# A change to a kernel

A Trainium2 kernel in raw Bass. Each change is traced through the code before it is run; then its result is given, and at the end why.

## The inputs

From the reference program:

~~~python
D_MODEL = 2048
BATCH = 1
SEQ = 256
DEPTH = 1
DEC_BATCH = 8
DEC_SEQ = 4
PAST_LEN = 2048
PAGE_SIZE = 128
N_MEM = 256
D_MIX = D_MODEL
D_A = D_MIX // 4
D_B = D_MIX // 4
D_C = D_MIX // 2
CONV_A_WIDTH = 31
S5_GROUP = 16
S5_GROUPS = D_B // S5_GROUP
S5_STATE = 64
SSD_HEAD_DIM = 64
SSD_HEADS = D_C // SSD_HEAD_DIM
SSD_GROUPS = 2
SSD_HPG = SSD_HEADS // SSD_GROUPS
SSD_STATE = 128
SSD_CONV_WIDTH = 4
SSD_CHUNK = 128
D_XBC = D_C + 2 * SSD_GROUPS * SSD_STATE
D_IN = 2 * D_A + D_B + D_C + D_XBC + SSD_HEADS
IN_SPLITS = (D_A, 2 * D_A, 2 * D_A + D_B, 2 * D_A + D_B + D_C, 2 * D_A + D_B + D_C + D_XBC)
XA_HEADS = 4
XA_HEAD_DIM = D_MODEL // XA_HEADS
D_FF = 5504
FFN_CONV_WIDTH = 3
EPS = 1e-6
kernel_name = "hymba_style_conv_s5_ssd_hybrid_step"
~~~

The reference program's inputs, by name, type and shape:

~~~text
x_prompt: float32 [1, 256, 2048]
x_sample: float32 [8, 4, 2048]
mem_prompt: float32 [1, 256, 2048]
cache_mem_k: float32 [1, 8, 256, 4, 512]
cache_mem_v: float32 [1, 8, 256, 4, 512]
state_conv_a: float32 [1, 8, 30, 512]
state_s5_re: float32 [1, 8, 32, 64]
state_s5_im: float32 [1, 8, 32, 64]
state_conv_c: float32 [1, 8, 3, 1536]
state_ssd: float32 [1, 8, 16, 64, 128]
state_ffn_conv: float32 [1, 8, 2, 5504]
norm_mix_w: float32 [1, 2048]
w_in: float32 [1, 2048, 4112]
conv_a_w: float32 [1, 31, 512]
conv_a_b: float32 [1, 512]
ln_a_w: float32 [1, 512]
ln_a_b: float32 [1, 512]
s5_lam_re: float32 [1, 32, 64]
s5_lam_im: float32 [1, 32, 64]
s5_log_dt: float32 [1, 32]
s5_b_re: float32 [1, 32, 64, 16]
s5_b_im: float32 [1, 32, 64, 16]
s5_c_re: float32 [1, 32, 16, 64]
s5_c_im: float32 [1, 32, 16, 64]
s5_d: float32 [1, 512]
s5_glu_w: float32 [1, 512, 512]
s5_glu_b: float32 [1, 512]
conv_c_w: float32 [1, 4, 1536]
conv_c_b: float32 [1, 1536]
ssd_dt_bias: float32 [1, 16]
ssd_a_log: float32 [1, 16]
ssd_d: float32 [1, 16]
ssd_norm_w: float32 [1, 1024]
w_out: float32 [1, 2048, 2048]
norm_xa_w: float32 [1, 2048]
norm_mem_w: float32 [1, 2048]
xa_wq: float32 [1, 2048, 2048]
xa_wk: float32 [1, 2048, 2048]
xa_wv: float32 [1, 2048, 2048]
xa_wo: float32 [1, 2048, 2048]
norm_ffn_w: float32 [1, 2048]
ffn_w_gate: float32 [1, 2048, 5504]
ffn_w_up: float32 [1, 2048, 5504]
ffn_conv_w: float32 [1, 3, 5504]
ffn_conv_b: float32 [1, 5504]
ffn_w_down: float32 [1, 5504, 2048]
final_norm_w: float32 [2048]
~~~

## The kernel

This version passes the check below. Parts that the changes do not touch are left out, as marked.

~~~python
import math
from contextlib import ExitStack
import concourse.bass as bass
from concourse import mybir
F32 = mybir.dt.float32
F32R = mybir.dt.float32r
ALU = mybir.AluOpType
ACT = mybir.ActivationFunctionType
AX = mybir.AxisListType
P = 128
D = 2048
KT = D // P
# ... lines 13 to 28 left out
NH, HP, NST = 16, 64, 128
YT = NH * HP // P
# ... lines 31 to 60 left out
    before = 0
# ... lines 62 to 75 left out
def hymba_step(nc, I, O):
    ctx = ExitStack()
    sems = {}
    def S(name):
        name = PLACE.get(name, (name, 0))[0]
        if name not in sems:
            sems[name] = ctx.enter_context(nc.semaphore(name))
        return sems[name]
    def at(name, count):
        return S(name), count + PLACE.get(name, (name, 0))[1]
    def alloc(stack, name, shape, dt=F32):
        return stack.enter_context(nc.sbuf_tensor(name, shape, dt))
    with ctx:
# ... lines 89 to 110 left out
        raw_lo = alloc(lev, "raw_lo", [P, 4, 1024], F32R)
        lev.close()
        raw = sb("raw", [P, 4, 1024])
# ... lines 114 to 132 left out
        khi = alloc(lev, "khi", [P, 2, 1024], F32R)
# ... lines 134 to 161 left out
        zs = alloc(mixers, "zs", [P, YT, T])
# ... lines 163 to 258 left out
        def cache(c):
            slot = CACHE_SLOT[c]
            return kv[:, slot, :, :] if slot < 3 \
                else raw[:, :, :].rearrange("p a b -> p (a b)").rearrange("p (t d) -> p t d", t=MT)
# ... lines 263 to 283 left out
        NKV = 8 * 8
        NS_B = NA + NKV
# ... lines 286 to 294 left out
        TOKENS_AT, STATES_AT, CB_AT, SSD_AT, SSD_HALF, SSD_STEP, GATE_AT = 1, 6, 9, 12, 3, 6, 60
# ... lines 296 to 302 left out
        def ssd_at(y, first):
            j, r = divmod(y - first, SSD_STEP)
            return j if r == 0 and 0 <= j < YT else None
# ... lines 306 to 310 left out
        def slab_dst(slot, width):
            return raw[:, slot, 0:2 * width].rearrange("p (k n) -> p k n", k=2)
# ... lines 313 to 342 left out
        def _(sp):
# ... lines 344 to 440 left out
            for half in range(2):
                c0 = half * DG * P
                def down(f, j):
                    sp.wait_ge(*at("w_lo", NB_DOWN + half * FT + f - 3))
                    slot = (NB_DOWN + half * FT + j) % 4
                    src = wd[f, :, c0:c0 + DG * P] if isinstance(f, int) \
                        else wd[bass.ds(f, 1), :, c0:c0 + DG * P].rearrange("a p n -> p (a n)")
                    sp.dma_start(raw[:, slot, :], src).then_inc(S(f"raw_loaded{slot}"), 16)
                def four(i):
                    for j in range(4):
                        down(4 * i + j, j)
                loop(sp, FT // 4, four)
                for j in range(FT % 4):
                    down(FT - FT % 4 + j, j)
            for n in range(4):
                for t in range(3):
                    w = P if t < 2 else NS
                    if t == 1:
                        sp.wait_ge(*at("y_read_d", n + 1))
                    else:
                        sp.wait_ge(*at("y_read_a", 2 * n + 1 + t // 2))
                    dst = O["y_prompt"][0, t * P:(t + 1) * P, n * 512:(n + 1) * 512] if t < 2 \
                        else O["y_sample"].rearrange("b l d -> (b l) d")[:, n * 512:(n + 1) * 512]
                    sp.dma_start(dst, yst[0:w, 3 * (n % 2) + t, :]).then_inc(S(f"st_y{n % 2}"), 16)
            for name, n in STORES.items():
                sp.wait_ge(*at(name, 16 * n))
        @block.gpsimd
        def _(pool):
            me = Own(pool, S("pool_step"))
            me.step(pool.memset(ident[:, :], 0.0))
            me.step(pool.memset(ones[:, :], 1.0))
            me.step(pool.memset(negmask[:, :], 0.0))
            me.step(pool.memset(negs[:, :], 0.0))
            me.step(pool.memset(bmask[:, :], 1.0))
            me.step(pool.memset(g4[:, :], 1.0))
            me.step(pool.memset(segmask[:, :], 1.0))
            me.sync()
            me.step(pool.affine_select(out=ident[:, :], in_=ident[:, :], compare_op=ALU.not_equal, fill=1.0,
                                       base=0, pattern=[[-1, P]], channel_multiplier=1))
            me.step(pool.affine_select(out=negmask[:, :], in_=negmask[:, :], compare_op=ALU.is_ge, fill=-1e30,
                                       base=0, pattern=[[1, P]], channel_multiplier=-1))
            vneg = v3(negs[:, :], NL)
            me.step(pool.affine_select(out=vneg, in_=vneg, compare_op=ALU.is_ge, fill=-1e30,
                                       base=0, pattern=[[NL, NB], [1, NL]], channel_multiplier=-1))
            me.step(pool.affine_select(out=g4[:, :], in_=g4[:, :], compare_op=ALU.is_ge, fill=0.0,
                                       base=0, pattern=[[-32, 4]], channel_multiplier=1))
            me.step(pool.memset(segmask[:, 0:1], 0.0))
            me.step(pool.memset(segmask[:, P:P + 1], 0.0))
            me.step(pool.memset(segmask[:, NP:T:NL], 0.0))
            me.sync()
            me.step(pool.affine_select(out=vneg, in_=vneg, compare_op=ALU.is_ge, fill=-1e30,
                                       base=0, pattern=[[-NL, NB], [0, NL]], channel_multiplier=1))
            me.step(pool.affine_select(out=g4[:, :], in_=g4[:, :], compare_op=ALU.is_ge, fill=0.0,
                                       base=15, pattern=[[32, 4]], channel_multiplier=-1))
            pool.memset(bpad[:, :, :, :], 0.0).then_inc(S("consts"), 1)
            pool.memset(ssq[:, :], 0.0).then_inc(S("consts"), 1)
            me.sync()
            pool.wait_ge(*at("consts", 2))
            def squares(ready, tiles=KT):
                for k in range(tiles):
                    pool.wait_ge(*at(ready, k + 1))
                    me.link(pool.tensor_tensor(sqt[:, :], xT[:, k, :], xT[:, k, :], ALU.mult))
                    q = pool.tensor_tensor(ssq[:, :], ssq[:, :], sqt[:, :], ALU.add)
                    if k == tiles - 1:
                        q.then_inc(S("ssq_done"), 1)
                    else:
                        me.link(q)
            for h in range(XH):
                rows_h = bmask[NS * h:NS * (h + 1), :]
                me.link(pool.affine_select(out=rows_h, in_=rows_h, compare_op=ALU.is_ge, fill=0.0,
                                           base=0, pattern=[[-NL, NB]], channel_multiplier=1))
                me.link(pool.affine_select(out=rows_h, in_=rows_h, compare_op=ALU.is_ge, fill=0.0,
                                           base=NL - 1, pattern=[[NL, NB]], channel_multiplier=-1))
            for j in range(SJ):
                pool.wait_ge(*at("s5_scanned", j + 1))
                g_ = gri[:, j % 2, :, :]
                if j >= 1:
                    pool.wait_ge(*at("s5_h", 2 * j))
                pool.tensor_tensor(hAB[:, 0, :, :], g_, tabC[:, j, :].unsqueeze(1).to_broadcast([P, 2, NP]),
                                   ALU.mult).then_inc(S("s5_prod"), 1)
                pool.tensor_tensor(hAB[:, 1, :, :], g_, tabS[:, j, :].unsqueeze(1).to_broadcast([P, 2, NP]),
                                   ALU.mult).then_inc(S("s5_prod"), 1)
            pool.wait_ge(*at("s5_hs", 1))
            for i in range(2):
# ... lines 525 to 531 stand in the diff
                    pool.tensor_tensor(vsplit(dec[:, h, :], 2), vsplit(dec[:, h, :], 2),
                                       cb[:, :, g, :], ALU.mult).then_inc(S("mixed"), 1)
# ... lines 534 to 545 stand in the diff
                me.link(pool.tensor_tensor(hbuf[:, 1, :], zs[:, j, :], zs[:, j, :], ALU.mult))
                q = pool.tensor_tensor(dst[:, :], dst[:, :], hbuf[:, 1, :], ALU.add)
                if j % 4 == 3:
                    q.then_inc(S("gate_sq"), 1)
                    pool.wait_ge(*at("gate_sq", j // 4 + 1))
                else:
                    me.link(q)
            for n, ready in enumerate(("x_out", "x_o", "x_down")):
                if n == 0:
                    pool.wait_ge(*at("gate_mm", 2))
                else:
                    pool.wait_ge(*at("sum_mm", n + 1))
                me.link(pool.memset(ssq[:, :], 0.0))
                if n == 2:
                    def pair(i, mt=GM):
                        for m in range(mt):
                            pool.wait_ge(*at("silu", 4 * i + m + 1))
                            pool.tensor_tensor(cg[:, m, :], cg[:, m, :], rstd[:, :], ALU.mult)\
                                .then_inc(S("gate_n"), 1)
                    loop(pool, FPAIRS, pair)
                    pair(FPAIRS, FTAIL)
                squares(ready, KT if n < 2 else DG)
                if n == 0:
                    pool.wait_ge(*at("q_read", 16))
                    pool.memset(qm[:, KT // 2:KT, :, :], 0.0).then_inc(S("qm_zero"), 1)
                    pool.wait_ge(*at("s_scores", KQ))
                    pool.wait_ge(*at("st_kv", 16 * STORES["st_kv"]))
                    pool.memset(pTm[:, :, :, :], 0.0).then_inc(S("pTm_zero"), 1)
            pool.wait_ge(*at("ssq_done", 3))
            for k in range(DG):
                pool.tensor_scalar(xT[:, k, :], xT[:, k, :], col(C_FIN + k), None, ALU.mult).then_inc(S("xw"), 1)
        @block.tensor
        def _(pe):
            def mm(out, l, r, start=True, stop=True):
                return pe.matmul(out, lhsT=l, rhs=r, start=start, stop=stop)
            pe.wait_ge(*at("consts", 1))
            pe.wait_ge(*at("x_loaded", 48))
            for k in range(KT):
                bk = B[4 + k % 3]
                if k >= 3:
                    pe.wait_ge(*at("s0_turned", k - 2))
                for t in range(2):
                    pe.transpose(bk[:, t * P:(t + 1) * P], xtok[:, t, k * P:(k + 1) * P], ident[:, :])
                if k == KT - 1:
                    pe.wait_ge(*at("mix_loaded", 16))
                    pe.transpose(B[0][:, 0:KT], rows[0:KT, 0, :], ident[0:KT, 0:KT])
                pe.transpose(bk[:, NP:T], xtok[0:NS, 2, k * P:(k + 1) * P], ident[0:NS, 0:NS]).then_inc(S("s0_t"), 1)
            pe.wait_ge(*at("norm_r", 2))
            for t in range(3):
                w = P if t < 2 else NS
                q = mm(B[7][:, t * P:t * P + w], xsum[0:w, 1, t:t + 1].to_broadcast([w, P]), ident[0:w, 0:w])
            q.then_inc(S("sum_mm"), 1)
            def in_group(g, hook):
                for s in range(8):
                    sl = 8 * g + s
                    wait_raw(pe, sl // 4, sl % 4)
                    w = slab_dst(sl % 4, GW)
                    for m in range(GM):
                        if s == 0 and g > 0:
                            pe.wait_ge(*at("in_read", 4 * (g - 1) + m + 1))
                        for kk in range(2):
                            if g == 0 and m == 0:
                                pe.wait_ge(*at("hmix", 2 * s + kk + 1))
                            q = mm(B[m][:, 0:T], w[:, kk, m * P:(m + 1) * P], hT[:, 2 * s + kk, :],
                                   s == 0 and kk == 0, s == 7 and kk == 1)
                        if s == 7:
                            q.then_inc(S("in_acc"), 1)
                    if s < 7:
                        q.then_inc(S("in_slab"), 1)
                    hook(8 * g + s)
            def s5_lhs(i, j):
                r = 32 * (j % 4)
                return bT[r:r + 32, i, j // 4, :], r
            def s5_in(j):
                if j >= 2:
                    pe.wait_ge(*at("s5_turned", 2 * (j - 1)))
                else:
                    pe.wait_ge(*at("s5_bus", 4))
                for i in range(2):
                    l, r = s5_lhs(i, j)
                    q = pe.matmul(B[4 + j % 2][:, i * NP:(i + 1) * NP], lhsT=l, rhs=uT[r:r + 32, j // 4, 0:NP],
                                  start=True, stop=True, tile_position=(r, 0))
                q.then_inc(S("s5_in"), 1)
            def s5_out(j):
                jt, r = j // 4, 32 * (j % 4)
                bk = B[6 + jt % 2]
                if j % 4 == 0 and jt >= 2:
                    pe.wait_ge(*at("s5_yd", jt - 1))
                if j == 0:
                    pe.wait_ge(*at("s5_bus", 4))
# ... lines 636 to 744 left out
                        s5_out(j)
                if x in (GLU_AT, GLU_AT + 1):
                    glu(2 * (x - GLU_AT))
                    glu(2 * (x - GLU_AT) + 1)
                if 0 <= x - EXPORT_AT < 5:
                    export(x - EXPORT_AT)
                if x == CONF_AT:
                    conf_sum("conv_a", va, 6)
                if x == CONF_AT + 2:
                    conf_sum("conf_sq", th, 7)
            for g in range(8):
                in_group(g, hook_in)
            def mem_bank(pair):
                return B[4 + pair if pair < 4 else 6 + pair % 2]
            def turn_mem(pair):
                if pair == 0:
                    pe.wait_ge(*at("memn", 2))
                    pe.wait_ge(*at("ex_read", 10))
                elif pair == 2:
                    pe.wait_ge(*at("conf_read", 1))
                elif pair >= 4:
                    pe.wait_ge(*at("m_lo", 2 * (pair - 1)))
                for k in (2 * pair, 2 * pair + 1):
                    for t in range(MT):
                        q = pe.transpose(mem_bank(pair)[:, (k % 2) * NM + t * P:(k % 2) * NM + (t + 1) * P],
                                         mtok[:, t, k * P:(k + 1) * P], ident[:, :])
                q.then_inc(S("mem_t"), 1)
            for pair in range(4):
                turn_mem(pair)
            def token_columns():
                pe.wait_ge(*at("dt_rows", 1))
                pe.wait_ge(*at("ex_read", 10))
                for q3 in range(3):
                    for c in range(3):
                        w = P if c < 2 else NS
                        q = pe.transpose(B[4][0:w, (q3 * 3 + c) * NH:(q3 * 3 + c + 1) * NH],
                                         dtr[:, q3, c * P:c * P + w], ident[0:NH, 0:NH])
                q = mm(B[4][:, 256:256 + NH], ones[0:NH, :], diag[:, :])
                q.then_inc(S("tok_mm"), 1)
            def token_rows(c):
                w = P if c < 2 else NS
                pe.wait_ge(*at("conv_c", 12))
                for hf in range(2):
                    bk = B[2 + hf]
                    if c == 0:
                        pe.wait_ge(*at("in_read", 32))
                    else:
                        pe.wait_ge(*at("xdt", 2 * (c - 1) + hf + 1))
                    for t in range(4):
                        q = pe.transpose(bk[0:w, t * P:(t + 1) * P], xc[:, 4 * hf + t, c * P:c * P + w], ident[:, :])
                    q.then_inc(S("x_t"), 1)
                bk = B[5]
                if c > 0:
                    pe.wait_ge(*at("btok", c))
                for g in range(2):
                    q = pe.transpose(bk[0:w, g * P:(g + 1) * P], xc[:, 8 + g, c * P:c * P + w], ident[:, :])
                q.then_inc(S("b_t"), 1)
            def c_b():
                for c in range(2):
                    for g in range(2):
                        mm(B[6][:, (2 * c + g) * P:(2 * c + g + 1) * P], xc[:, 8 + g, c * P:(c + 1) * P],
                           xc[:, 10 + g, c * P:(c + 1) * P])
                for g in range(2):
                    q = mm(B[7][0:NS, g * NS:(g + 1) * NS], xc[:, 8 + g, NP:T], xc[:, 10 + g, NP:T])
                q.then_inc(S("cb_mm"), 1)
            def chunk_state(c):
                pe.wait_ge(*at("xds", c + 1))
                pe.wait_ge(*at("btok", 3))
                if c == 0:
                    pe.wait_ge(*at("xdt", 6))
                else:
                    pe.wait_ge(*at("st_read", 2))
                for g in range(2):
                    q = mm(B[2 + g][:, :], btok[:, c, g, :], xds[:, g * 512:(g + 1) * 512])
                q.then_inc(S("st_mm"), 1)
            def final_state():
                pe.wait_ge(*at("st_read", 4))
                for j in range(YT):
                    q = pe.transpose(B[2 + j // 4][:, (j % 4) * P:(j % 4 + 1) * P], xds[:, j * P:(j + 1) * P], ident[:, :])
                q.then_inc(S("st_mm"), 1)
# ... lines 825 to 831 stand in the diff
                        if s == 0 and g > 0:
                            pe.wait_ge(*at("kv_read", 2 * (g - 1) + t + 1))
                        if s == 0 and g == 0:
                            pe.wait_ge(*at("in_read", 28 + t + 1))
                        for kk in range(2):
                            k = 2 * s + kk
                            if g == 0 and t == 0:
                                pe.wait_ge(*at("m_lo", k + 1))
                            xh, xl = mhi[:, k, t * P:(t + 1) * P], mlo[:, k, t * P:(t + 1) * P]
                            mm(B[t][:, :], xh, wh[:, kk, :], k == 0, False)
                            mm(B[t][:, :], xh, wl[:, kk, :], False, False)
                            q = mm(B[t][:, :], xl, wh[:, kk, :], False, k == KT - 1)
                        if s == 7:
                            q.then_inc(S("kv_acc"), 1)
                    if s < 7:
                        q.then_inc(S("kv_slab"), 1)
                    hook(8 * g + s)
            def k_turn(g):
                for i in range(2):
                    pe.wait_ge(*at("kv_read", 2 * g + 2))
                    if i == 0:
                        pe.wait_ge(*at("cb_read", 2) if g == 0 else at("upd_read", (2, 6, 8)[g - 1]))
                    for d in range(2):
                        for t in range(MT):
                            c0 = g * GW + (2 * i + d) * P
                            q = pe.transpose(B[6 + i][:, d * NM + t * P:d * NM + (t + 1) * P],
                                             vtok[:, t, c0:c0 + P], ident[:, :])
                    q.then_inc(S("k_t"), 1)
            def head_bcast(h, n=P):
                return ident[0:NH, h:h + 1].to_broadcast([NH, n])
            def ssd_a(j):
                for h in range(2):
                    if j > 0:
                        pe.wait_ge(*at("seg", 6 * (j - 1) + 3 * h + 3))
                    elif h == 0:
                        pe.wait_ge(*at("st_out", 1))
                    mm(B[2 + h][:, 0:T], head_bcast(2 * j + h), R_CS).then_inc(S("abc"), 1)
                if j > 0:
                    pe.wait_ge(*at("yo_read", j))
                else:
                    pe.wait_ge(*at("tok_read", 3))
                for h in range(2):
                    q = pe.matmul(B[4][HP * h:HP * (h + 1), 0:P + NS], lhsT=head_bcast(2 * j + h, HP),
                                  rhs=R_CS[:, P:T], start=True, stop=True, tile_position=(0, HP * h))
                q.then_inc(S("ebc"), 1)
                pe.wait_ge(*at(f"s0_loaded{j % 2}", 16 * (j // 2 + 1)))
                pe.wait_ge(*at("kT_read", (2, 4, 0, 6, 8)[j]) if j < 5 and j != 2 else at("upd_read", 2 * j))
                for b in range(NB):
                    q = pe.transpose(B[6 + b // 4][:, (b % 4) * P:(b % 4 + 1) * P], s0[:, j % 2, b, :], ident[:, :])
                    if b % 4 == 3:
                        q.then_inc(S("s0_t_mm"), 1)
            def ssd_b(j):
                g = j // 4
                if j > 0:
                    pe.wait_ge(*at("gated", j))
                else:
                    pe.wait_ge(*at("btok", 3))
                for h in range(2):
                    hd = 2 * j + h
                    r = HP * h
                    pe.wait_ge(*at("mixed", 4 * j + 2 * h + 2))
                    for c in range(2):
                        pe.matmul(B[5][r:r + HP, c * P:(c + 1) * P], lhsT=xdt[:, c, hd * HP:(hd + 1) * HP],
                                  rhs=dec[:, h, c * P:(c + 1) * P], start=True, stop=True, tile_position=(0, r))
                    q = pe.matmul(B[5][r:r + HP, NP:T], lhsT=xdt[0:NS, 2, hd * HP:(hd + 1) * HP],
                                  rhs=decs[:, h, :], start=True, stop=True, tile_position=(0, r))
                    q.then_inc(S("y_mm"), 1)
                pe.wait_ge(*at("eb_ready", j + 1))
                pe.wait_ge(*at("s0_T", 2 * j + 2))
                mm(B[4][:, 256:256 + P], pvT[:, j * P:(j + 1) * P], xc[:, 10 + g, P:NP])
                for b in range(NB):
                    q = mm(B[4][:, 384 + NL * b:384 + NL * (b + 1)], s0T[:, b, :],
                           xc[:, 10 + g, NP + NL * b:NP + NL * (b + 1)])
                q.then_inc(S("yo_mm"), 1)
                pe.wait_ge(*at("masked_b", g + 1))
                for i in range(2):
                    q = mm(B[6 + i][:, :], xds[0:NS, j * P:(j + 1) * P],
                           bm[:, 4 * i:4 * i + 4, :].rearrange("p b n -> p (b n)"))
                q.then_inc(S("upd_mm"), 1)
            def gate_sums():
# ... lines 912 to 916 left out
            def hook_kv(y):
# ... lines 918 to 931 left out
                j = ssd_at(y, SSD_AT)
                if j is not None:
# ... lines 934 to 936 left out
                j = ssd_at(y, SSD_AT + SSD_HALF)
                if j is not None:
# ... lines 939 to 947 left out
            def split_group(g, bank0, bank_free, ready, width=GW, between=None):
                for s in range(8):
                    pe.wait_ge(*at("w_lo", 8 * g + (s + 1)))
                    early = isinstance(g, int) and g == G_OUT and s < 2
                    wh, wl = (khi[:, s, :], raw_lo[:, s, :]) if early else (whi[:, s % 2, :], wlo[:, s % 2, :])
# ... lines 953 to 1172 left out
        def _(sc_):
# ... lines 1174 to 1328 left out
            def k_split(y):
                wait_raw(sc_, (NA + y) // 4, y % 4)
                wait_used_A(sc_, NA + y - 2) if y >= 2 else sc_.wait_ge(*at("conv_c_taps", 12))
                a(khi[:, y % 2, :], raw[:, y % 4, :], ACT.Copy).then_inc(S("kw_hi" if y < NKV else "w_hi"), 1)
# ... lines 1333 to 1335 left out
            k_split(0)
# ... lines 1337 to 1364 left out
            def split(g, s, width=GW):
# ... lines 1366 to 1371 left out
                a(whi[:, slot, 0:2 * width], raw[:, s % 4, 0:2 * width], ACT.Copy).then_inc(S("w_hi"), 1)
# ... lines 1373 to 1389 left out
            def ssd_decay(j):
                if 0 < j < YT - 1:
# ... lines 1392 to 1414 left out
            for y in range(NKV):
                k_split(y + 1)
# ... lines 1417 to 1428 left out
                j = ssd_at(y, SSD_AT + 1)
                if j is not None:
                    ssd_decay(j)
                j = ssd_at(y, SSD_AT + 2)
                if j is not None:
                    ssd_states(j)
                j = ssd_at(y, SSD_AT + SSD_HALF + 2)
                if j is not None:
# ... lines 1437 to 1442 left out
            k_split(NKV + 1)
# ... lines 1444 to 1474 left out
            for j in range(YT):
# ... lines 1476 to 1601 left out
            for half in range(2):
                base = half * FT
                def down(f, j, turn):
# ... lines 1605 to 1611 left out
                    a(whi[:, slot, :], raw[:, n % 4, :], ACT.Copy).then_inc(S("w_hi"), 1)
# ... lines 1613 to 1639 left out
        def _(v):
# ... lines 1641 to 1676 left out
            me.link(ts(c(3), c(3), MAGIC, None, ALU.subtract))
# ... lines 1678 to 1707 left out
            me.step(tt(c(23), c(23), c(24), ALU.subtract))
# ... lines 1709 to 1722 left out
            for i, (x, y, op) in enumerate(((0, 1, ALU.subtract), (2, 3, ALU.add))):
# ... lines 1724 to 1771 left out
            for c0, n, w in ((0, 2, P), (NP, NB, NL)):
                seg_ = R_CS[:, c0:c0 + n * w].rearrange("p (a b) -> p a b", b=w)
                q = tt(R_END[:, c0:c0 + n * w].rearrange("p (a b) -> p a b", b=w),
                       seg_[:, :, w - 1:w].to_broadcast([NH, n, w]), seg_, ALU.subtract)
# ... lines 1776 to 1788 left out
            while n < NP:
                er, ei = sc[:, 16, :], sc[:, 17, :]
                step = min(n, 32)
                for o in range(0, n, step):
# ... lines 1793 to 1802 left out
                    me.step(tt(tabC[:, :, n + o:n + o + step], t1, t2, ALU.subtract))
# ... lines 1804 to 1810 left out
                if n < NP:
# ... lines 1812 to 1816 left out
                    me.step(tt(er, a, b_, ALU.subtract))
# ... lines 1818 to 1829 left out
            for l in range(NL):
# ... lines 1831 to 1837 left out
                me.step(tt(ta, ta, tb, ALU.subtract))
# ... lines 1839 to 1849 left out
            def s5_turn_back(j):
# ... lines 1851 to 1855 left out
                tt(hri[:, j % 2, 0, :], hAB[:, 0, 0, :], hAB[:, 1, 1, :], ALU.subtract).then_inc(S("s5_h"), 1)
# ... lines 1857 to 1861 left out
            for j in range(SJ):
# ... lines 1863 to 1873 left out
                me.step(tt(g_[:, 1, :], tAB[:, 0, 1, :], tAB[:, 1, 0, :], ALU.subtract))
# ... lines 1875 to 1894 left out
            def gate_lo(m):
                v.wait_ge(*at("cat_b_hi", m + 1))
                stt(hlo[:, 4 + m, :], hbuf[:, m % 2, :], 0.5, hhi[:, 4 + m, :].bitcast(F32), ALU.mult, ALU.subtract)\
# ... lines 1898 to 1958 left out
            def mem_lo(k):
                v.wait_ge(*at("m_hi", k - k % 2 + 2))
                bk = B[4 + k // 2 if k < 8 else 6 + (k // 2) % 2]
                stt(mlo[:, k, :], bk[:, (k % 2) * NM:(k % 2 + 1) * NM], col(C_MEM + k), mhi[:, k, :].bitcast(F32),
                    ALU.mult, ALU.subtract).then_inc(S("m_lo"), 1)
            def k_split(y):
                v.wait_ge(*at("kw_hi", y + 1) if y < NKV else at("w_hi", y - NKV + 1))
                tt(raw_lo[:, y % 4, :], raw[:, y % 4, :], khi[:, y % 2, :].bitcast(F32), ALU.subtract)\
                    .then_inc(S("kw_lo" if y < NKV else "w_lo"), 1)
# ... lines 1968 to 1970 left out
            k_split(0)
# ... lines 1972 to 1975 left out
            def conf_end(y):
# ... lines 1977 to 1982 left out
                if y == 2:
                    for t in range(4):
                        v.wait_ge(*at("cat_a_hi", t + 1))
                        tt(hlo[:, t, :], va[:, t, :], hhi[:, t, :].bitcast(F32), ALU.subtract)\
# ... lines 1987 to 1990 left out
                v.wait_ge(*at("st_conv_a", 32))
                v.wait_ge(*at("st_conv_c", 96))
                v.wait_ge(*at("tok_mm", 1))
                src = B[4][:, 0:9 * NH].rearrange("p (q c h) -> p q c h", q=3, c=3)
                dst = tokT[:, :, :].rearrange("p (q c) h -> p q c h", q=3)
                v.tensor_copy(dst[:, :, 0:2, :], src[:, :, 0:2, :]).then_inc(S("tok_read"), 1)
                v.tensor_copy(dst[0:NS, :, 2, :], src[0:NS, :, 2, :]).then_inc(S("tok_read"), 1)
                v.tensor_copy(ecl[:, :], B[4][:, 256:256 + NH]).then_inc(S("tok_read"), 1)
                v.wait_ge(*at("tok_read", 3))
            def token_rows(c):
                w = P if c < 2 else NS
                for hf in range(2):
                    v.wait_ge(*at("x_t", 2 * c + hf + 1))
                    tt(v3(xdt[0:w, c, hf * 512:(hf + 1) * 512], HP), v3(B[2 + hf][0:w, :], HP),
                       per_head(0, c, w, 8 * hf, 8), ALU.mult).then_inc(S("xdt"), 1)
                v.wait_ge(*at("b_t", c + 1))
                v.tensor_copy(btok[0:w, c, :, :], v3(B[5][0:w, 0:2 * P], P)).then_inc(S("btok"), 1)
                if c == 2:
                    v.wait_ge(*at("xdt", 6))
                    tt(v3(xds[:, :], HP), v3(xdt[:, 0, :], HP), per_head(2, 0, P), ALU.mult).then_inc(S("xds"), 1)
            def chunk_state(c):
                v.wait_ge(*at("st_mm", c + 1))
                if c == 0:
                    for g in range(2):
                        v.tensor_copy(pvT[:, g * 512:(g + 1) * 512], B[2 + g][:, :]).then_inc(S("st_read"), 1)
                    tt(v3(xds[:, :], HP), v3(xdt[:, 1, :], HP), per_head(2, 1, P), ALU.mult).then_inc(S("xds"), 1)
                else:
                    v.wait_ge(*at("st_read", 2))
                    me.link(tt(v3(xds[:, :], HP), v3(pvT[:, :], HP), ecl[:, :].unsqueeze(2).to_broadcast([P, NH, HP]),
                               ALU.mult))
                    for g in range(2):
                        part = xds[:, g * 512:(g + 1) * 512]
                        tt(part, B[2 + g][:, :], part, ALU.add).then_inc(S("st_read"), 1)
            def final_state():
                v.wait_ge(*at("st_mm", 3))
                me.step(v.tensor_copy(s0T[:, 0:4, :], v3(B[2][:, :], P)))
                v.tensor_copy(s0T[:, 4:8, :], v3(B[3][:, :], P)).then_inc(S("st_out"), 1)
            def masked_b(g):
                tt(bm[:, :, :], btok[0:NS, 2, g, :].unsqueeze(1).to_broadcast([NS, NB, NST]),
                   bmask[0:NS, :].unsqueeze(2).to_broadcast([NS, NB, NST]), ALU.mult).then_inc(S("masked_b"), 1)
            def c_b():
                v.wait_ge(*at("cb_mm", 1))
                v.tensor_copy(cb[:, :, :, :], B[6][:, :].rearrange("p (c g n) -> p c g n", c=2, g=2))\
                    .then_inc(S("cb_read"), 1)
                v.tensor_copy(cbs[:, :, :], v3(B[7][0:NS, 0:2 * NS], NS)).then_inc(S("cb_read"), 1)
            def sample_tokens():
                v.wait_ge(*at("btok", 3))
                masked_b(0)
                tt(v3(xds[0:NS, :], HP), v3(xdt[0:NS, 2, :], HP), per_head(2, 2, NS), ALU.mult).then_inc(S("xds"), 1)
            def ssd_a(j):
                for h in range(2):
                    hd = 2 * j + h
                    v.wait_ge(*at("abc", hd + 1))
                    if j > 0:
                        v.wait_ge(*at("y_mm", 2 * (j - 1) + h + 1))
                    for c in range(2):
                        stt(dec[:, h, c * P:(c + 1) * P], B[2 + h][:, c * P:(c + 1) * P],
                            tokT[:, 3 + c, hd:hd + 1], negmask[:, :], ALU.subtract, ALU.add).then_inc(S("seg"), 1)
                    stt(decs[:, h, :], B[2 + h][0:NS, NP:T], tokT[0:NS, 5, hd:hd + 1], negs[:, :],
                        ALU.subtract, ALU.add).then_inc(S("seg"), 1)
            def ssd_b(j):
                v.wait_ge(*at("yo_mm", j + 1))
                tt(yo[:, :], B[4][:, 256:256 + P + NS], eb[:, :], ALU.mult).then_inc(S("yo_read"), 1)
                me.link(stt(hbuf[:, 0, :], xc[:, j, :], col(C_SSDD + j), B[5][:, 0:T], ALU.mult, ALU.add))
                v.wait_ge(*at("yo_read", j + 1))
                me.link(tt(hbuf[:, 0, P:T], hbuf[:, 0, P:T], yo[:, :], ALU.add))
                tt(zs[:, j, :], zs[:, j, :], hbuf[:, 0, :], ALU.mult).then_inc(S("gated"), 1)
            def ssd_update(j):
                v.wait_ge(*at("upd_mm", j + 1))
                v.wait_ge(*at("s0_decayed", j + 1))
                for i in range(2):
                    part = s0[:, j % 2, 4 * i:4 * i + 4, :]
                    tt(part, v3(B[6 + i][:, :], NST), part, ALU.add).then_inc(S("upd_read"), 1)
                if j == 3:
                    masked_b(1)
            def gate_root(g):
                v.wait_ge(*at("gate_s", g + 1))
                buf = rstd[:, :] if g == 0 else hbuf[:, 0, :]
                me.link(v.reciprocal(buf, buf))
            def gate_scale(j):
# ... lines 2071 to 2077 stand in the diff
                conf_end(y)
                if y == TOKENS_AT + 1:
                    token_columns()
                if TOKENS_AT + 2 <= y < TOKENS_AT + 5:
                    token_rows(y - TOKENS_AT - 2)
                if y in (STATES_AT, STATES_AT + 1):
                    chunk_state(y - STATES_AT)
                if y == STATES_AT + 2:
                    final_state()
                if y == CB_AT:
                    c_b()
                if y == CB_AT + 1:
                    sample_tokens()
                j = ssd_at(y, SSD_AT)
                if j is not None:
                    ssd_a(j)
                j = ssd_at(y, SSD_AT + SSD_HALF)
                if j is not None:
                    ssd_b(j)
                j = ssd_at(y, SSD_AT + SSD_HALF + 1)
                if j is not None:
                    ssd_update(j)
                if y == GATE_AT:
                    for g in range(2):
                        v.wait_ge(*at("gate_mm", g + 1))
                        if g == 0:
                            v.wait_ge(*at("gated", YT))
                        ts(rstd[:, :] if g == 0 else hbuf[:, 0, :], B[2 + g][:, 0:T], 1.0 / 512, EPS,
                           ALU.mult, ALU.add).then_inc(S("gate_read"), 1)
                if y in (GATE_AT + 1, GATE_AT + 2):
                    gate_root(y - GATE_AT - 1)
                if y == NKV - 1:
                    for j in range(4):
                        gate_scale(j)
            k_split(NKV + 1)
            for j in range(4, YT):
                gate_scale(j)
            def split(g, s, width=GW):
                v.wait_ge(*at("w_hi", 8 * g + (s + 1)))
                wsl = slice(0, 2 * width)
                tt(wlo[:, s % 2, wsl], raw[:, s % 4, wsl], whi[:, s % 2, wsl].bitcast(F32), ALU.subtract)\
                    .then_inc(S("w_lo"), 1)
            def one(t, i):
                return t[:, i, :] if isinstance(i, int) else t[:, bass.ds(i, 1), :].rearrange("p a b -> p (a b)")
            def bank_of(i, m):
                return B[m] if not isinstance(i, int) or i < 3 else B[4 + m]
            def x_add(g0, name, i, m):
                v.wait_ge(*at("b_acc", 4 * (g0 + i) + (m + 1)))
                x_ = one(xT, 4 * i + m)
                tt(x_, bank_of(i, m)[:, 0:T], x_, ALU.add).then_inc(S(name), 1)
            def q_scale(i, m):
                v.wait_ge(*at("b_acc", 4 * (G_Q + i) + (m + 1)))
                tt(one(qT, 4 * i + m), bank_of(i, m)[:, 0:T], rstd[:, :], ALU.mult).then_inc(S("q_read"), 1)
            def h_lo(n, w_col, name, k):
                v.wait_ge(*at("h_hi", KT * (n - 1) + k + 1))
                stt(hlo[:, k, :], xT[:, k, :], col(w_col + k), hhi[:, k, :].bitcast(F32), ALU.mult, ALU.subtract)\
                    .then_inc(S(name), 1)
            def groups_1_to_3(g0, evac, after_slab):
                with v.Fori(1, 3) as i:
                    split(g0 + i, 0)
                    for m in range(GM):
                        evac(i - 1, m)
                    for s in range(1, 8):
                        split(g0 + i, s)
                split(g0 + 3, 0)
                for m in range(GM):
                    evac(2, m)
                for s in range(1, 8):
                    split(g0 + 3, s)
                    after_slab(s)
            def h_lo_early(n, w_col, name):
                def after_slab(s):
                    if s >= 2:
                        for k in (2 * s - 4, 2 * s - 3):
                            h_lo(n, w_col, name, k)
                return after_slab
            def first_group_after_norm(n, g, w_col, name, evac, meanwhile=None):
                split(g, 0)
                split(g, 1)
                for m in range(GM):
# ... lines 2158 to 2170 left out
            for j in range(YT):
                v.wait_ge(*at("cat_c_hi", j + 1))
                q = tt(hlo[:, 8 + j, :], zs[:, j, :], hhi[:, 8 + j, :].bitcast(F32), ALU.subtract)
# ... lines 2174 to 2196 left out
            def o_lo(n):
                h, l = divmod(n, 2)
                v.wait_ge(*at("o_hi", n + 1))
                tt(hlo[:, 4 * h:4 * h + 4, l * P:(l + 1) * P], v3(B[4][:, :], P),
                   hhi[:, 4 * h:4 * h + 4, l * P:(l + 1) * P].bitcast(F32), ALU.subtract).then_inc(S("o_lo"), 1)
# ... lines 2202 to 2237 left out
            tt(hlo[:, :, NP:T].rearrange("p (h d) t -> p h d t", d=4),
               B[5][:, :].rearrange("p (d h t) -> p h d t", d=4, h=XH),
               hhi[:, :, NP:T].bitcast(F32).rearrange("p (h d) t -> p h d t", d=4), ALU.subtract)\
# ... lines 2241 to 2318 left out
            for half in range(2):
                base = half * FT
                def down(f, j):
                    slot = (NB_DOWN + base + j) % 2
                    v.wait_ge(*at("w_hi", NB_DOWN + base + f + 1))
                    tt(wlo[:, slot, :], raw[:, (NB_DOWN + base + j) % 4, :], whi[:, slot, :].bitcast(F32),
                       ALU.subtract).then_inc(S("w_lo"), 1)
                    v.wait_ge(*at("a_hi", base + f + 1))
                    tt(alo[:, slot, :], one(act, f), ahi[:, slot, :].bitcast(F32), ALU.subtract)\
# ... lines 2328 to 2379 left out
~~~

## The check

Each version is built for the chip and then run in the instruction-level simulator with its race detector on. The run must end, and the outputs must be finite and agree with the reference within bounds. A version can fail by a data race, a semaphore race, a deadlock, NaN or inf, wrong values, a read of memory that it has not written, or a refusal by the build. The simulator fills memory that was never written with NaN and refuses most reads of bytes that still belong to an earlier tile. The race detector takes semaphore waits and drains, with what follows from them, as order. Queue order serves between TensorE's matmuls and transposes, except in the row-tile case below; on another engine it does not order a compute instruction's write after an earlier compute instruction's read, whatever the distance. It also counts as data races, when nothing orders them, two engines on one PSUM bank and 32-partition quadrant, reads included; two matmuls from different row tiles of one tiling mode into one bank and quadrant; and two Pool instructions in which different Q7 cores both read or both write the same 16 partitions, the cores being counted from each operand's start partition. A wait on an engine's compute instruction covers its earlier compute instructions. Most reads of SBUF or PSUM bytes last written under another tensor's name are refused, padding included.

## Change 1, to the kernel above

~~~diff
--- before.py
+++ after.py
@@ -525,7 +525,11 @@
                 last = hsr[:, i, :, :].rearrange("p j (b l) -> p b j l", l=NL)[:, :, :, NL - 1]
                 pool.tensor_copy(s0s[:, i, :].rearrange("p (b j) -> p b j", j=SJ), last).then_inc(S("s5_fin"), 1)
             me.link(pool.memset(sqt[:, :], 0.0))
-            for j in range(YT):
+            def k_split(y):
+                pool.wait_ge(*at("kw_hi", y + 1))
+                pool.tensor_tensor(raw_lo[:, y % 4, :], raw[:, y % 4, :], khi[:, y % 2, :].bitcast(F32),
+                                   ALU.subtract).then_inc(S("kw_lo_pool"), 1)
+            def ssd_mix(j):
                 g = j // 4
                 for h in range(2):
                     pool.wait_ge(*at("decay", 4 * j + 2 * h + 1))
@@ -534,12 +538,22 @@
                     pool.wait_ge(*at("decay", 4 * j + 2 * h + 2))
                     pool.tensor_tensor(decs[:, h, :], decs[:, h, :], cbs[:, g, :], ALU.mult)\
                         .then_inc(S("mixed"), 1)
+            def s0_decay(j):
                 pool.wait_ge(*at("eb_ready", j + 1))
                 pool.wait_ge(*at("s0_T", 2 * j + 2))
                 last = eb[:, P:P + NS].rearrange("p (b l) -> p b l", l=NL)[:, :, NL - 1]
                 pool.tensor_tensor(s0[:, j % 2, :, :], s0[:, j % 2, :, :],
                                    last.unsqueeze(2).to_broadcast([P, NB, NST]), ALU.mult)\
                     .then_inc(S("s0_decayed"), 1)
+            for y in range(NKV - 1):
+                if y % 2 == 0:
+                    k_split(y + 1)
+                j = ssd_at(y, SSD_AT + 1)
+                if j is not None:
+                    ssd_mix(j)
+                j = ssd_at(y, SSD_AT + 2)
+                if j is not None:
+                    s0_decay(j)
             for j in range(YT):
                 pool.wait_ge(*at("gated", j + 1))
                 dst = ssq if j < 4 else sqt
@@ -825,7 +839,7 @@
             def kv_group(g, hook):
                 for s in range(8):
                     sl = NA + 8 * g + s
-                    pe.wait_ge(*at("kw_lo", 8 * g + s + 1))
+                    pe.wait_ge(*at("kw_lo_pool" if s % 2 else "kw_lo", (8 * g + s) // 2 + 1))
                     wh = khi[:, sl % 2, :].rearrange("p (k n) -> p k n", k=2)
                     wl = raw_lo[:, sl % 4, :].rearrange("p (k n) -> p k n", k=2)
                     for t in range(MT):
@@ -2071,7 +2085,8 @@
                 stt(zs[:, j, :], zs[:, j, :], col(C_SNW + j), rstd[:, :] if j < 4 else hbuf[:, 0, :],
                     ALU.mult, ALU.mult).then_inc(S("gate_scaled"), 1)
             for y in range(NKV):
-                k_split(y + 1)
+                if y % 2:
+                    k_split(y + 1)
                 if y < 4:
                     mem_lo(8 + 2 * y)
                     mem_lo(9 + 2 * y)
~~~

### Trace

1. The hunks, in order.
- Hunk 1 (Pool): adds a Pool `k_split(y)` that waits on `kw_hi`, reads `raw[:, y % 4, :]` and `khi[:, y % 2, :]`, writes `raw_lo[:, y % 4, :]` and increments the new `kw_lo_pool`; the head of the old `j` loop becomes `ssd_mix(j)`.
- Hunk 2 (Pool): the tail becomes `s0_decay(j)`; a loop over `y` in 0..62 calls `k_split(y + 1)` for even `y`, `ssd_mix` at `SSD_AT + 1`, `s0_decay` at `SSD_AT + 2`.
- Hunk 3 (PE): `kv_group` waits on `kw_lo_pool` for odd `s` and on `kw_lo` for even `s`, at count `(8 * g + s) // 2 + 1`.
- Hunk 4 (Vector): `k_split(y + 1)` is issued for odd `y` only.

2. Is every slab split once? `NKV = 64`. Pool, `y` = 0, 2, ..., 62, splits slabs 1, 3, ..., 63: 32 increments of `kw_lo_pool`. Vector splits slab 0 before the loop, then for `y` = 1, 3, ..., 63 slabs 2, 4, ..., 64. Slabs 0..62 even give 32 increments of `kw_lo`; slab 64 and `k_split(NKV + 1)` increment `w_lo` as before. All 66 slabs are covered once.

3. Do the PE counts match? Slab 0: `kw_lo >= 1`, Vector's first split. Slab 1: `kw_lo_pool >= 1`. Slab 2: `kw_lo >= 2`. Slab 31 (g = 3, s = 7): `kw_lo_pool >= 16`, the 16th odd slab. Slab 62: `kw_lo >= 32`; slab 63: `kw_lo_pool >= 32`. Each semaphore has one incrementing engine, and each count is met by exactly the split that PE needs. The `khi` write by Scalar precedes the split through `kw_hi`, so PE's read of `wh` is covered too.

4. Who else counts `kw_lo`? Its total drops from 64 to 32. The Sync engine refills `raw[:, slot, :]` and must know that the split has read the slot. The printed down loop waits on `w_lo` at `... + f - 3` for this purpose. The loads of the key/value slabs stand in lines 344 to 440, which are left out, as are `wait_used_A` and the `PLACE` table that `at` consults. A wait there on `kw_lo` above 32 would never be met; no printed line shows one, and the diff edits no such line. The printed evidence is that Scalar frees `khi` with `wait_used_A(sc_, NA + y - 2)`, a use-of-slab wait, and that PE raises `kv_slab` or `kv_acc` after each slab. PE's slab n follows split n by step 3, so a wait on PE's use covers the split on either engine.

5. Overwrite of `khi[:, y % 2, :]`. Scalar writes slab y after `wait_used_A(sc_, NA + y - 2)`. The previous reader of that slot is split y - 2, on Pool for odd y. By its name and argument the wait is for slab y - 2 having been used; PE's use came after `kw_lo_pool` for that slab. For y = 65, the slot 1 reader is Pool's slab 63, closed by `kw_lo_pool >= 32` ahead of PE's last slab.

6. Overwrite of `raw_lo[:, y % 4, :]`. Slots 1 and 3 now go to Pool. Pool's write of slab 5 into slot 1 must follow PE's reads of slab 1. Chain: Pool waits `kw_hi >= 6`; Scalar's copy for slab 5 waited for use of slab 3; PE matmuls complete in program order per the Trainium skill, "TensorE: Matmul & The Clock Gate", so slab 1's reads are over. Vector's `k_split(65)` writes slot 1 after `w_hi >= 2`, behind Scalar's wait for slab 63, which covers PE's reads of slab 61 and Pool's write of it. The first write, slab 1, waits `kw_hi >= 2`, behind Scalar's `conv_c_taps >= 12`; this is the same single wait that Vector's split carried. That wait still puts Vector's compute up to the last of the `conv_c_taps` ahead of the write; whether `raw_lo` shares bytes with tensors other than `raw` that Vector touched after that depends on allocation lines left out.

7. Is the operation legal on Pool? All three operands are SBUF, all 128 partitions from partition 0, so the Trainium skill's ban on GpSimd in PSUM ("PSUM — Partial Sum Buffer") is not touched. Inputs are F32 (`khi` through `bitcast(F32)`); the output `raw_lo` is F32R. On a GpSimd write of float32r, by build or by rounding, the Trainium skill does not say. The subtraction is the same fp32 `raw - khi`, so the residual equals Vector's up to that output conversion. This point stays open.

8. Neighbours on Pool. Before the first split stands `me.link(pool.memset(sqt[:, :], 0.0))`, another tensor. Consecutive splits touch slots 1, 3, 1, ...; the repeat of a slot is ordered by step 6. `ssd_mix` touches `dec`, `decs`, `cb`, `cbs`; `s0_decay` touches `s0`, `eb`. None overlaps `raw`, `khi` or `raw_lo` by name. The split's operands all start at partition 0, so each Q7 core keeps its own 16 partitions. The order mix(0), decay(0), mix(1), ... is unchanged: mix at y = 13, 19, ..., 55, decay at y = 14, 20, ..., 56, all inside 0..62, with all waits kept.

9. Can Pool's in-order queue close a cycle? Sequence near j = 0: y = 12 split(13), y = 13 `ssd_mix(0)`, y = 14 split(15) then `s0_decay(0)`, y = 16 split(17).
- `ssd_mix(0)` waits on `decay`, from Scalar's `ssd_decay(0)` at y = 13, behind Scalar's `k_split(14)`, which needs use of slab 12. It needs `seg` from Vector's `ssd_a(0)` at y = 12, which needs `abc` from PE's hook at `SSD_AT`, after slab 12. None needs split(15).
- split(15) waits `kw_hi >= 16`, Scalar's y = 14 copy, needing use of slab 13, which needs split(13), already issued.
- `s0_decay(0)` waits `eb_ready >= 1` and `s0_T >= 2`, tied by position to Scalar's `ssd_decay` and `ssd_states` at y = 13 and 14 (bodies left out), both ahead of Scalar's copy of slab 17.
- PE's hook at y = 15, `ssd_b(0)`, needs `mixed`, given before split(15). Vector's `ssd_update(0)` at y = 16 needs `s0_decayed >= 1`, given before split(17).
The last trip, j = 7 (y = 54 to 58), has the same parity since `SSD_STEP = 6`. No cycle forms.

10. Start and end of the Pool loop. split(1) sits behind `s5_hs` and the `s5_fin` copies, work of the input phase, whose PE hooks precede `kv_group`. After split(63), Pool runs the gate squares and raises `gate_sq`. split(63) needs `kw_hi >= 64`, so use of slab 61. PE's `gate_sums` presumably consumes `gate_sq`; `hook_kv` lines that place it are left out. Vector waits `gate_mm` at `y == GATE_AT` = 60 and issues split(62) only at y = 61. So: `gate_mm` needs the sums in `ssq` and `sqt`, which Pool completes only after split(63).

11. Follow that. Pool's split(63) precedes all `gate_sq` increments. PE's slab 62 needs `kw_lo >= 32`, Vector's split(62) at y = 61, behind Vector's `gate_mm` wait at y = 60. So `gate_mm` must come from PE before slab 62. Independently of hook position: Vector at y = 60 waits `gate_mm`, and `gate_mm` needs `gate_sq` from Pool after split(63), which needs `kw_hi >= 64`. Scalar's copy 63 needs use of slab 61 by PE and follows copy 62 (use of 60). If `gate_sums` stands in the hook of y ≤ 60, PE blocks on `gate_sq` before slab 61, so slab 61 is never used. Vector waits at y = 60 right after `k_split(61)` in the passing version, and the printed pairs `SSD_AT` and `SSD_AT + SSD_HALF` use the same y on PE and Vector, which puts `gate_sums` at `GATE_AT` = 60. The cycle: PE hook 60 → `gate_sq` → Pool split(63) → `kw_hi >= 64` → use of slab 61 → PE past hook 60.

12. Weighing. Steps 2 to 9 close, with the byte sharing of step 6, the float32r output of step 7 and the unseen `kw_lo` consumers of step 4 open. Step 11 gives a cycle on every schedule if PE's gate sums follow slab 60, which `GATE_AT = 60` and the matching hook positions indicate; only a placement in hook 61 would escape. `gate_sq` has no printed waiter but Pool itself, and the squares exist for `gate_mm`. The forecast is a deadlock near slab 60.

Verdict before the run: it deadlocks (chance of passing: 10 in 100).

### Result

The version deadlocked.

~~~text
DeadlockException: Deadlock detected!
simulate(): machine quiescent with 10 timeline(s) still parked — deadlock:
  Core 0: PE waits for PL, PL waits for ACT, ACT waits for DVE, DVE waits for PE.
  The program has branches, so an instruction said to be still to come may never run.
  Core 0: PE is stuck at I-3902 (EventSemaphore, just before kernel.py:594): gate_sq (Sem150) is 0 and must be >= 1. PL I-1277 (TensorTensor, kernel.py:561) would add 1, but comes 11 instructions after I-1258, where PL is stuck; 1 more instruction would add to it.
  Core 0: PL is stuck at I-1258 (TensorTensor, kernel.py:530): kw_hi (Sem142) is 63 and must be >= 64. ACT I-9463 (Activation, kernel.py:1346) would add 1, but comes 3 instructions after I-9458, where ACT is stuck.
  Core 0: ACT is stuck at I-9458 (Activation, kernel.py:1456): dve_mixers (Sem117) is 16 and must be >= 17. DVE I-12110 (TensorScalarPtr, kernel.py:2120) would add 1, but comes 1 instruction after I-12109, where DVE is stuck; 23 more instructions would add to it.
  Core 0: DVE is stuck at I-12109 (EventSemaphore, just before kernel.py:2120): gate_mm (Sem151) is 0 and must be >= 1. PE I-3903 (Matmult, kernel.py:594) would add 1, but
~~~

## Trying a fix

Step 11 found this cycle. The message matches it: PE waits `gate_sq` >= 1, Pool waits `kw_hi` >= 64 for split(63), Scalar waits `dve_mixers` >= 17, and Vector waits `gate_mm` >= 1. The gate squares must precede split(63) in Pool's queue.

~~~diff
--- before.py
+++ after.py
@@ -546,5 +546,5 @@
                                    last.unsqueeze(2).to_broadcast([P, NB, NST]), ALU.mult)\
                     .then_inc(S("s0_decayed"), 1)
-            for y in range(NKV - 1):
+            for y in range(NKV - 2):
                 if y % 2 == 0:
                     k_split(y + 1)
@@ -565,4 +565,5 @@
                 else:
                     me.link(q)
+            k_split(NKV - 1)
             for n, ready in enumerate(("x_out", "x_o", "x_down")):
                 if n == 0:
~~~

The loop now ends with split(61). The squares need only `gated` up to 8, from Vector's y = 57, so both `gate_sq` increments precede split(63). That split still precedes the `gate_mm` wait, and the totals stay 32 and 32. A race could remain hidden: Pool's first `raw_lo` write against earlier Vector work on shared bytes, or a left-out raw refill wait. The printed order makes a pass likely. Chance of passing: 76 in 100.

The patched version passed the check.

The run confirms that the four-engine cycle is gone; the patched version was not run on a chip. The patch cures the fault and keeps all 32 Pool splits. "Step 11 found this cycle" is false: step 11 closed through "use of slab 61", not through `dve_mixers` and Vector. Split(63) now also waits for `gated`, an order its data does not need. By the printed waits, the squares could also stand between splits 59 and 61.

## Why change 1 failed

The rule is that a wait blocks everything behind it on its engine. The Trainium skill, "PSUM — Partial Sum Buffer", calls the ScalarE, VectorE and GpSimdE queues strict FIFO. Before the change the squares were safe because Pool had no wait on Scalar's slab copies.

A chip would hang too (not run): each of the four waits needs an increment that is queued behind another of them.

The trace in hindsight. The forecast of a deadlock near slab 60 was right. Steps 10 and 11 decided it by placing the squares behind split(63). Step 11's own closing link rested on left-out `hook_kv` and `wait_used_A`; the message shows Scalar stopped earlier, behind Vector.

Step 12's "only a placement in hook 61 would escape" is false: the reported cycle holds with PE in either hook.

Steps 4, 5, 6 and 9 also rested on left-out lines. The patched version keeps the Pool split and the halved `kw_lo`. That settles the doubts of steps 4, 6 and 7 for the build and simulator, not for the chip.

To carry over. When work with a new semaphore wait is moved onto an engine's queue, list the increments that are queued behind each such wait. For each, check whether the increment that satisfies the wait depends on it, directly or through other engines.
